# A change to a kernel

A Trainium2 kernel in raw Bass. Each change is traced through the code before it is run; then its result is given, and at the end why.

## The inputs

From the reference program:

~~~python
D_MODEL = 1024
BATCH = 1
SEQ = 256
DEPTH = 2
N_EVEN = (DEPTH + 1) // 2
N_ODD = DEPTH // 2
RMS_EPS = 1e-6
SSM_GROUP = 16
SSM_GROUPS = D_MODEL // SSM_GROUP
SSM_STATE = 64
SSM_CHUNK = 128
DT_MIN = 1e-3
DT_MAX = 1e-1
MLA_HEADS = 16
MLA_NOPE = 64
MLA_ROPE = 32
MLA_V = 64
MLA_QK = MLA_NOPE + MLA_ROPE
MLA_Q_RANK = 384
MLA_KV_RANK = 256
ROPE_THETA = 10000.0
Q_BLOCK = 128
FFN_DIM = 2816
N_EXPERTS = 8
TOP_K = 2
EXPERT_DIM = 1792
kernel_name = 'hybrid_s5_mla_moe_sandwich_adaln'
~~~

The reference program's inputs, by name, type and shape:

~~~text
x: float32 [1, 256, 1024]
c: float32 [1, 1024]
positions: int32 [1, 256]
norm_g: float32 [2, 4, 1024]
w_ada: float32 [2, 1024, 6144]
b_ada: float32 [2, 6144]
ssm_a_re: float32 [1, 64, 64]
ssm_a_im: float32 [1, 64, 64]
ssm_log_dt: float32 [1, 64]
ssm_b_re: float32 [1, 64, 64, 16]
ssm_b_im: float32 [1, 64, 64, 16]
ssm_c_re: float32 [1, 64, 16, 64]
ssm_c_im: float32 [1, 64, 16, 64]
ssm_d: float32 [1, 1024]
ssm_w_glu: float32 [1, 1024, 2048]
ffn_w_in: float32 [1, 1024, 5632]
ffn_w_out: float32 [1, 2816, 1024]
mla_w_in: float32 [1, 1024, 672]
mla_q_norm: float32 [1, 384]
mla_kv_norm: float32 [1, 256]
mla_w_uq: float32 [1, 384, 1536]
mla_w_ukv: float32 [1, 256, 2048]
mla_w_o: float32 [1, 1024, 1024]
moe_w_router: float32 [1, 1024, 8]
moe_b_router: float32 [1, 8]
moe_w_in: float32 [1, 8, 1024, 3584]
moe_w_out: float32 [1, 8, 1792, 1024]
~~~

## The kernel

This version passes the check below. Parts that the changes do not touch are left out, as marked.

~~~python
import math
from contextlib import ExitStack
import numpy as np
import concourse.bass as bass
from concourse import mybir
F32, F32R, I32, U32 = mybir.dt.float32, mybir.dt.float32r, mybir.dt.int32, mybir.dt.uint32
ALU, ACT, AX = mybir.AluOpType, mybir.ActivationFunctionType, mybir.AxisListType
P = 128
D = 1024
DT = D // P
SEQ = 256
TT = SEQ // P
EPS = 1e-6
# ... lines 14 to 21 stand in the diff
QK = NOPE + ROPE
QR, KR = 384, 256
PROJ = QR + KR + ROPE
HALF = ROPE // 2
SCALE = QK ** -0.5
NEG = -1e30
RING = 6
# ... lines 29 to 32 left out
TWO_PI_2 = float(np.float32(round((2 * math.pi - TWO_PI_1) * 2 ** 21) / 2 ** 21))
TWO_PI_3 = float(np.float32(2 * math.pi - TWO_PI_1 - TWO_PI_2))
INV_2PI = float(np.float32(1 / (2 * math.pi)))
# ... lines 36 to 39 left out
def raw_stream():
# ... lines 41 to 43 left out
    ada = list(range(24, 48))
# ... lines 45 to 73 left out
def program(nc, x_in, c_in, pos_in, norm_g, w_ada, b_ada, a_re, a_im, log_dt, b_re, b_im, c_re, c_im, d_in,
# ... lines 75 to 77 left out
    with ctx:
        KB = 1024
        BASE = 16512
        def at(name, shape, kb, dtype=F32):
            return nc.alloc_sbuf_tensor_at(name, shape, dtype, offset=BASE + int(kb * KB))
# ... lines 83 to 85 left out
            return nc.dram_tensor(name, shape, F32, kind="Internal").ap()
        RAW = at("raw", [P, RING, UNIT], 0)
        HI = at("w_hi", [P, RING, UNIT], 48, F32R)
        LO = at("w_lo", [P, RING, UNIT], 96, F32R)
        O = at("s5_out_map", [P, 2, GI, L + 1, GH], 48)
# ... lines 91 to 114 stand in the diff
        AROWS = at("a_rows", [96, 2, NS], 139.5)
        LDT = at("ldt_rows", [96, 2], 140)
        AT = at("a_t", [P, 96], 140.5)
        X = at("x", [P, TT, D], 144)
        TOK = at("tok", [P, TT, D], 152)
# ... lines 120 to 122 left out
        JUNK = at("junk", [P, 2, D], 176)
        JUNK0 = at("junk0", [P, 2, D], 188)
# ... lines 125 to 132 left out
        MROW = at("mod_rows", [4, 2, 256], 198)
# ... lines 134 to 144 left out
        PB = at("probs", [P, 2, 384], 196)
# ... lines 146 to 153 left out
        YACC = at("y_acc", [P, TT, D], 184)
# ... lines 155 to 173 left out
        IDENT = at("ident", [P, P], kc)
        VEC = at("vec_t", [P, 88], kc + .5)
        MOD = at("mod_t", [P, NSEC, DT], kc + .875)
        CS = at("rope_cs", [P, 2, TT, HALF], kc + 1.25)
        ST = at("stats", [P, 32], kc + 1.5)
# ... lines 179 to 183 left out
        PS = ctx.enter_context(nc.psum_tensor("ps", [P, 8, 512], F32))
# ... lines 185 to 196 left out
        EPSC = at("eps_c", [P, 1], kc + 3.125 + .1875)
        WSL = at("slot_w", [P, 1], kc + 3.125 + .28125)
        CNT = nc.alloc_sbuf_tensor_at("expert_counts", [P, 16], I32, offset=BASE + int((kc + 3.125 + .3125) * KB))
        INVF = at("inv_freq", [P, HALF], kc + 3.125 + .21875)
        scr_u = scratch("scr_u", [D, L, NJ])
        scr_y = scratch("scr_y", [D, L, NJ])
        scr_gate = scratch("scr_gate", [4, D])
        scr_x = scratch("scr_x", [SEQ, D])
        raw_in = [sem(f"raw_in{i}") for i in range(RING)]
# ... lines 206 to 208 left out
        def sems(text):
            return [sem(n) for n in text.split()]
        ada_used, hi_done, lo_done, unit_used = sems("ada_used hi_done lo_done unit_used")
        at_ok, ident_ok, iota_ok, rows_in, a_in, bn_in, cn_in, x_ld, pos_ld = sems(
            "at_ok ident_ok iota_ok rows_in a_in bn_in cn_in x_ld pos_ld")
        vec_ps, vec_ok, ldt_ok, at_ps, ct_ps, ct_ok, cact_ok, cb_ok = sems(
# ... lines 215 to 226 stand in the diff
        x_out, p_sb, p_rt, p_nrm, p_ps, p_f32, p_hi, p_lo = sems(
            "x_out p_sb p_rt p_nrm p_ps p_f32 p_hi p_lo")
        cs_arg, cs_ok, q_sb, q_rope, k_rope, kf_ok, vv_ok = sems(
            "cs_arg cs_ok q_sb q_rope k_rope kf_ok vv_ok")
        qk_ps, qk_sb, s_mm, s_max, e_ok, pn_ok, pt_ps, pt_sb, o_mm, o_hi, o_lo = sems(
            "qk_ps qk_sb s_mm s_max e_ok pn_ok pt_ps pt_sb o_mm o_hi o_lo")
        rc_in, tri_ok, lgt_mm, lgt_sb, lg_ps, td_ok, te_ok, msk_ok, pos_ps, hot_ok, ovf_ok = sems(
            "rc_in tri_ok lgt_mm lgt_sb lg_ps td_ok te_ok msk_ok pos_ps hot_ok ovf_ok")
        g_mm, g_f32, g_hi, g_lo, e_silu, e_prod, t_ps, t_hi, t_lo, pt1_ps, pt1_sb, ysb_ok, sc_mm, acc_ok = sems(
            "g_mm g_f32 g_hi g_lo e_silu e_prod t_ps t_hi t_lo pt1_ps pt1_sb ysb_ok sc_mm acc_ok")
        v_in = [sem(f"v_in{i}") for i in range(2)]
        v_used, v_hot, v_gps, v_x, v_gu, v_silu, v_prod, v_tps, v_t, v_y, v_sc, v_acc = sems(
            "v_used v_hot v_gps v_x v_gu v_silu v_prod v_tps v_t v_y v_sc v_acc")
        out_done = sem("out_done")
        def most_crowded(eng):
            eng.wait_ge(ovf_ok, 1)
# ... lines 243 to 252 left out
        def link(eng, s, box, ins):
            box[0] += 1
            ins.then_inc(s, 1)
            eng.wait_ge(s, box[0])
        block = ctx.enter_context(nc.Block())
        def wait_raw(eng, r):
            eng.wait_ge(raw_in[r % RING], RAW_COUNT[r])
        def step_piece(kind, s, w_in2, w_out2):
            if kind == "C":
                return "p (k n) -> p k n", dict(k=2), w_out2[s * FB:(s + 1) * FB, :].rearrange("(k p) n -> p k n", p=P)
            half = "AB".index(kind)
            src = w_in2.rearrange("(k p) (g n) -> p k g n", p=P, g=2)
# ... lines 265 to 301 left out
        def wait_raw_moe(eng, i, m):
            if isinstance(i, int):
                return wait_raw(eng, RAW_OF_W[moe_at(i, m)])
            r = RAW_OF_W[moe_at(1, m)]
            grows = RAW_COUNT[r + 6 * MSTEPS] - RAW_COUNT[r]
            eng.wait_ge(raw_in[r % RING], i * grows + (RAW_COUNT[r] - grows))
        def moe_loop(eng, pair):
            pair(0, True, False)
# ... lines 310 to 340 stand in the diff
            for src in (norm_g.rearrange("l i (t p) -> (l i t) p", p=P), d_in.rearrange("(t p) -> t p", p=P),
                        c_in.rearrange("a (t p) -> (a t) p", p=P), q_norm.rearrange("(t p) -> t p", p=P),
                        kv_norm.rearrange("(t p) -> t p", p=P)):
# ... lines 344 to 349 stand in the diff
                dst = dst.rearrange(form, **dims) if dims else dst
                for g in range(dims.get("g", 1)):
                    part = (dst[:, :, g, :], src[:, :, g, :]) if "g" in dims else (dst, src)
                    sp.dma_start(*part).then_inc(raw_in[slot], 16)
            looped = 6 * MSTEPS - 1
            for r, (kind, n) in enumerate(STREAM[:RAW_OF_W[V_MOE + looped]]):
                if r == RAW_OF_W[RING]:
                    sp.wait_ge(y2_ok, 4)
                    for tau in range(1, L, 2):
# ... lines 359 to 369 stand in the diff
                    src = w_ada[s // 6, 2 * kk * P:2 * (kk + 1) * P, (s % 6) * D:(s % 6 + 1) * D]
                    sp.dma_start(RAW[:, slot, :].rearrange("p (k n) -> p k n", k=2),
                                 src.rearrange("(k p) n -> p k n", p=P)).then_inc(raw_in[slot], 16)
                else:
                    load(slot, n)
            with sp.Fori(1, NE // 2) as i:
                for m in range(-1, looped):
                    sp.wait_ge(lo_done, moe_at(i, m - RING + 1))
                    slot = (RAW_OF_W[V_MOE] + m) % RING
                    tau, q = divmod(m + 1, 3)
                    j, s = divmod(tau - q // 2, MSTEPS)
                    if q < 2:
                        src = moe_in[bass.ds(i * 2 + j, 1), :, :].rearrange("o (k p) (g n) -> p (o k) g n", p=P, g=2)
                        dst = RAW[:, slot, :].rearrange("p (k g n) -> p k g n", k=4, g=2)
                        for g in range(2):
                            sp.dma_start(dst[:, :, g, :], src[:, 4 * q:4 * q + 4, g, s * FB:(s + 1) * FB])\
                                .then_inc(raw_in[slot], 16)
                    else:
                        src = moe_out[bass.ds(i * 2 + j, 1), s * FB:(s + 1) * FB, :].rearrange("o (k p) n -> p (o k) n", p=P)
                        sp.dma_start(RAW[:, slot, :].rearrange("p (k n) -> p k n", k=2), src).then_inc(raw_in[slot], 16)
            sp.wait_ge(lo_done, V_ALL - RING)
            load(RAW_OF_W[V_ALL - 1] % RING, V_ALL - 1)
            def pass_weights(e, k):
                w_e = moe_in[bass.ds(e, 1), :, :].rearrange("o (k p) (g n) -> p (o k) g n", p=P, g=2)
                wo_e = moe_out[bass.ds(e, 1), :, :].rearrange("o (s k p) n -> s p (o k) n", k=2, p=P)
                for s in range(MSTEPS):
                    if s == 0:
                        sp.wait_ge(v_hot, k * 3 + 1)
                    elif s >= 2:
                        sp.wait_ge(v_used, k * MSTEPS + s - 1)
# ... lines 400 to 402 left out
                    sp.dma_start(VDN[:, s % 2, :, :], wo_e[s, :, :, :]).then_inc(v_in[s % 2], 16)
            most = most_crowded(sp)
            sp.wait_ge(lo_done, V_ALL)
            second_passes(sp, most, pass_weights)
        def wait_section_free(eng, s):
            if s in GATES:
                eng.wait_ge(gate_out[GATES.index(s)], 16)
            else:
                eng.wait_ge(mod_ok, sum(1 for i in range(s + 1) if i not in GATES))
        @block.gpsimd
        def _(pool):
            chain = [0]
            def link_(ins):
                link(pool, pch, chain, ins)
# ... lines 417 to 419 left out
            for g2 in range(2):
                for c, b in enumerate((b_re, b_im)):
                    pool.dma_start(BN[g2 * NS:(g2 + 1) * NS, c, :, :],
                                   b[g2 * GI:(g2 + 1) * GI, :, :].rearrange("g p h -> p g h")).then_inc(bn_in, 16)
# ... lines 424 to 429 left out
            pool.memset(EPSC[:, :], EPS).then_inc(iota_ok, 1)
            def section_rows(s):
# ... lines 432 to 434 left out
                pool.dma_start(BROW[:, s % 2, :], b_ada[l, kind * D:(kind + 1) * D].rearrange("(c n) -> c n", c=4))\
                    .then_inc(bias_in[s % 2], 16)
                pool.dma_start(NROW[:, s % 2, :], norm_g[l, 1 if kind == 2 else 3, :].rearrange("(c n) -> c n", c=4))\
                    .then_inc(bias_in[s % 2], 16)
            def gate_store(s):
                pool.wait_ge(mrow_ok, s + 1)
                pool.dma_start(scr_gate[GATES.index(s), :].rearrange("(c n) -> c n", c=4), MROW[:, s % 2, :])\
# ... lines 442 to 458 stand in the diff
            section_rows(5)
            gate_store(5)
            pool.wait_ge(yt_ok, DT)
            pool.wait_ge(gate_out[0], 16)
            pool.dma_start(GROW[:, :], scr_gate[0, :].partition_broadcast(P)).then_inc(gate_in, 16)
            section_rows(6)
            pool.wait_ge(res_ok, TT)
# ... lines 466 to 487 left out
        def _(pe):
            mm, tr = nc.tensor.matmul, nc.tensor.transpose
# ... lines 490 to 500 left out
            tr(PS[:, 2, 0:85], ROWS[0:85, :], IDENT[0:85, 0:85]).then_inc(vec_ps, 1)
            pe.wait_ge(a_in, 48)
            pe.wait_ge(ldt_ok, 1)
            tr(PS[:, 3, 0:96], AROWS[:, :, :].rearrange("a g p -> a (g p)"), IDENT[0:96, 0:96]).then_inc(at_ps, 1)
# ... lines 505 to 511 left out
            def ada(n):
                s, kk = divmod(n, 4)
                wait_raw(pe, RAW_OF_ADA[n])
                if n == 0:
                    pe.wait_ge(cb_ok, 1)
                if kk == 0 and s >= 2 and s not in (6, 7):
                    old = s - 2
                    pe.wait_ge(wide_ok, old + 1)
                    if old not in GATES:
                        pe.wait_ge(mod_ok, sum(1 for i in range(old + 1) if i not in GATES))
                for k in range(2):
                    for c4 in range(4):
                        last = mm(PS[32 * c4:32 * c4 + 32, ada_bank(s), 0:256], CB[:, 2 * kk + k, :],
                                  RAW[:, RAW_OF_ADA[n] % RING, k * D + c4 * 256:k * D + (c4 + 1) * 256],
                                  start=kk == 0 and k == 0, stop=kk == 3 and k == 1)
                last.then_inc(ada_used, 1)
            def mod_columns(s):
                pe.wait_ge(mrow_ok, s + 1)
                for half in range(2):
                    last = mm(PS[:, ada_bank(s), 256 + half:256 + half + 7:2], MROW[0:4, s % 2, half * P:(half + 1) * P],
                              IDENT[0:4, 0:4], start=True, stop=True)
                last.then_inc(mod_ps, 1)
            def r_round(r):
                for c in range(2):
                    n = 2 * r + c
                    pe.wait_ge(rblk_ok, n + 1)
                    if n >= 2:
                        pe.wait_ge(rt_ok, n - 1)
                    for q in range(4):
                        last = tr(PS[:, 6 + c, q * P:(q + 1) * P],
                                  RBLK[:, c, q, :, :].rearrange("p t h -> p (t h)"), IDENT[:, :])
                    last.then_inc(rt_ps, 1)
            def norm(m, src):
                pe.wait_ge(n_tok, TT * (m + 1))
                for r in range(4):
                    if r >= 2:
                        pe.wait_ge(n_f32, DT * m + 2 * (r - 1))
                    for dt in (2 * r, 2 * r + 1):
                        for tt in range(TT):
# ... lines 551 to 612 stand in the diff
                for half in range(2):
                    v = V_GLU + 2 * n + half
                    wait_unit(v)
                    w = unit(v, "p (k n) -> p k n", k=4)
                    for tt in range(TT):
                        for k in range(4):
                            kt = 4 * half + k
                            if n == 0 and tt == 0:
                                pe.wait_ge(zl_ok, kt + 1)
# ... lines 622 to 625 left out
                        elif half == 1:
# ... lines 627 to 667 left out
            pe.wait_ge(res_ok, 2 * TT)
# ... lines 669 to 734 left out
            def head_values(h):
# ... lines 736 to 739 left out
                dst = PS[b * VD:(b + 1) * VD, 6 + pair % 2, 0:SEQ]
# ... lines 741 to 840 left out
            def expert_pair(i, first, last_pair):
                for tau in range(2 * MSTEPS):
# ... lines 843 to 848 left out
                    for half, m in enumerate((a, b)):
                        pe.wait_ge(lo_done, moe_at(i, m) + 1)
                        if s == 0:
                            pe.wait_ge(g_lo, e * 2 + half + 1)
# ... lines 853 to 911 left out
        def _(act):
            chain = [0]
            def link_(ins):
                link(act, ach, chain, ins)
            af, cp = nc.scalar.activation, ACT.Copy
            done = [0]
            def split_to(v_end):
                while done[0] < v_end:
                    v = done[0]
                    slot, w = v % RING, unit_width(v)
                    wait_raw(act, RAW_OF_W[v])
                    if v >= RING:
                        act.wait_ge(unit_used, v - RING + 1)
                    af(HI[:, slot, 0:w], RAW[:, RAW_OF_W[v] % RING, 0:w], cp).then_inc(hi_done, 1)
                    done[0] += 1
            act.dma_start(LDT[64:96, :], log_dt.rearrange("(x g) -> g x", x=2),
                          allow_slow_non_contiguous=True).then_inc(a_in, 16)
            for i, a in enumerate((a_re, a_im)):
                act.dma_start(AROWS[32 * i:32 * i + 32, :, :], a.rearrange("(x g) p -> g x p", x=2)).then_inc(a_in, 16)
            for c, cc in enumerate((c_re, c_im)):
# ... lines 932 to 938 stand in the diff
            af(SM[:, 18, :], SM[:, 1, :], ACT.Exp)
            af(SM[:, 19, :], SM[:, 1, :], ACT.Tanh, scale=0.5)
            af(SM[:, 20, :], SM[:, 1, :], ACT.Exp, scale=float(L)).then_inc(fun_ok, 1)
            act.wait_ge(vec_ok, 1)
# ... lines 943 to 948 stand in the diff
            def wide(s):
                act.wait_ge(ada_used, 4 * (s + 1))
                if s >= 2:
                    act.wait_ge(row_in[s % 2], 16 * (s // 2))
                af(WIDE[:, s % 2, :], PS[:, (4 if s < 6 else 6) + s % 2, 0:256], cp).then_inc(wide_ok, 1)
                act.wait_ge(wide_ok, s + 1)
                if s >= 2:
                    wait_section_free(act, s - 2)
                act.dma_start(MROW[:, s % 2, :], WIDE[0:P:32, s % 2, :]).then_inc(row_in[s % 2], 16)
            def rt_copy(n):
# ... lines 959 to 1004 stand in the diff
                              Y2[GH * tau:GH * (tau + 1), :, :, :].rearrange("p a c j -> p (a c) j")).then_inc(y_out, 16)
            act.dma_start(X[:, :, :], x_in[0].rearrange("(t p) n -> p t n", p=P)).then_inc(x_ld, 16)
            split_to(2)
            act.wait_ge(y_out, 16 * L)
            act.dma_start(YT[:, :, :, :], scr_y.rearrange("(a p) t j -> p a t j", p=P)).then_inc(yt_in, 16)
            split_to(4)
            for dt in range(DT):
                act.wait_ge(yt_ok, dt + 1)
                link_(af(H32[:, dt, :].rearrange("p (j t) -> p t j", t=L), YT[:, dt, :, :], ACT.Gelu_apprx_tanh))
                af(AH[:, dt, :], H32[:, dt, :], cp).then_inc(zh_ok, 1)
# ... lines 1015 to 1025 left out
            def residual_stats(n, pieces):
# ... lines 1027 to 1030 left out
                af(ST[:, 16:18], ST[:, 14:16], ACT.Sqrt, bias=EPSC[:, :], scale=1.0 / D).then_inc(r_rt, 1)
# ... lines 1032 to 1037 left out
            for t in range(FSTEPS):
                va = V_FFN + 3 * t - (1 if t else 0)
                for ft in range(2):
# ... lines 1041 to 1051 left out
                    af(GTH[:, f % 4, :], FP[:, f % 4, :], cp).then_inc(f_hi, 1)
# ... lines 1053 to 1075 left out
            af(ST[:, 6:8], ST[:, 2:4], ACT.Sqrt, bias=EPSC[:, :], scale=1.0 / KR).then_inc(p_rt, 1)
            for i in range(5):
                act.wait_ge(p_f32, i + 1)
                af(CQH[:, i, :], C32[:, i, :], cp).then_inc(p_hi, 1)
# ... lines 1080 to 1090 left out
            for b in range(4):
                kv = PS[:, (6 + b) % 8, :].rearrange("p (h d) -> p h d", h=4)
                af(KF[:, 0, 4 * b:4 * b + 4, 0:NOPE], kv[:, :, 0:NOPE], cp).then_inc(kf_ok, 1)
                af(VV[:, 0, 4 * b:4 * b + 4, :], kv[:, :, NOPE:], cp).then_inc(vv_ok, 1)
            split_to(V_MLA + 12)
            for i in range(H + 3):
# ... lines 1097 to 1102 left out
                if 0 <= h < H:
                    b = h % 2
                    act.wait_ge(s_max, h + 1)
                    for tt in range(TT):
                        pr = PB[:, b, 0:P] if tt == 0 else PB[:, b, P:]
                        last = af(pr, pr, ACT.Exp, bias=ST[:, 4 + 2 * b + tt:5 + 2 * b + tt], scale=SCALE,
                                  accum_out=ST[:, 8 + 2 * b + tt:9 + 2 * b + tt])
# ... lines 1110 to 1130 left out
            def gather_columns(e, b, r, first=False):
# ... lines 1132 to 1134 left out
                for q in range(4):
                    scale, shift = MOD[:, 10, 4 * r + q:4 * r + q + 1], MOD[:, 9, 4 * r + q:4 * r + q + 1]
# ... lines 1137 to 1141 left out
            def weighted_rows(e, b, first, last_expert):
# ... lines 1143 to 1147 left out
                af(YSB[:, :], PS[:, 2 * b:2 * b + 2, :].rearrange("p a n -> p (a n)"), cp,
                   scale=WSL[:, 0:1]).then_inc(ysb_ok, 1)
# ... lines 1150 to 1212 left out
            act.wait_ge(u_out, 16 * DT)
            act.wait_ge(y_out, 16 * L)
# ... lines 1215 to 1218 left out
        def _(dve):
            chain = [0]
            v_ = nc.vector
            def link_(ins):
                link(dve, dch, chain, ins)
            tt_, ts_, stt = v_.tensor_tensor, v_.tensor_scalar, v_.scalar_tensor_tensor
# ... lines 1225 to 1233 left out
            def cmul(out, x, y, t):
# ... lines 1235 to 1239 left out
                ins = tt_(out[1], out[1], t[1], ALU.add)
# ... lines 1241 to 1254 left out
            v_.tensor_copy(AROWS[64:96, :, :], LDT[64:96, :].unsqueeze(2).broadcast_to([32, 2, NS])).then_inc(ldt_ok, 1)
# ... lines 1256 to 1265 left out
            dve.wait_ge(dt_ok, 1)
            tt_(sm(1), are, sm(0), ALU.mult).then_inc(tre_ok, 1)
# ... lines 1268 to 1272 left out
            reduce_angle(sm(6, 2), sm(11, 2), sm(26, 2), 0.25).then_inc(ang_ok, 1)
            dve.wait_ge(cact_ok, 1)
            v_.tensor_copy(CB[:, :, :], ST[:, 24:32].unsqueeze(2).broadcast_to([P, DT, 32])).then_inc(cb_ok, 1)
            dve.wait_ge(fun_ok, 2)
# ... lines 1277 to 1290 left out
            tt_(sm(27), sm(27), sm(28), ALU.add)
            link_(tt_(sm(29), sm(29), sm(30), ALU.subtract))
            tt_(sm(31), sm(27), sm(24), ALU.mult)
            link_(tt_(sm(32), sm(29), sm(24), ALU.mult))
            tb = [RTMP[:, i, :].rearrange("p (g h) -> p g h", g=GI) for i in range(2)]
            dve.wait_ge(bn_in, 64)
            fb = [sm(31 + i).unsqueeze(2).broadcast_to([P, GI, GH]) for i in range(2)]
            link_(cmul([BB[:, c, :, :] for c in range(2)], fb, [BN[:, c, :, :] for c in range(2)], tb))
            def pw(t0, t1):
                return [PW[:, c, :, t0:t1] for c in range(2)]
            def tmp(n):
                return [RTMP[:, i, 0:GI * n].rearrange("p (g n) -> p g n", g=GI) for i in range(2)]
            link_(cmul(pw(2, 3), pw(1, 2), pw(1, 2), tmp(1)))
# ... lines 1304 to 1310 stand in the diff
            dve.wait_ge(bb_ok, 1)
            def r_block(r):
                g = slice(4 * r, 4 * r + 4)
                if r:
                    dve.wait_ge(rt_ps, 2 * r)
                sh = [P, 4, L, GH]
                p = [PWR[:, c, g, :].unsqueeze(3).broadcast_to(sh) for c in range(2)]
                b = [BB[:, c, g, :].unsqueeze(2).broadcast_to(sh) for c in range(2)]
                o = [RBLK[:, c, :, :, :] for c in range(2)]
                t = [RTMP[:, i, :].rearrange("p (g t h) -> p g t h", g=4, t=L) for i in range(2)]
                tt_(o[0], p[0], b[0], ALU.mult)
                tt_(t[0], p[1], b[1], ALU.mult)
                tt_(o[1], p[0], b[1], ALU.mult)
                link_(tt_(t[1], p[1], b[0], ALU.mult))
                tt_(o[0], o[0], t[0], ALU.subtract).then_inc(rblk_ok, 1)
                tt_(o[1], o[1], t[1], ALU.add).then_inc(rblk_ok, 1)
            def mod_rows(s):
                dve.wait_ge(row_in[s % 2], 16 * (s // 2 + 1))
                dve.wait_ge(bias_in[s % 2], 32 * (s // 2 + 1))
                rows = MROW[:, s % 2, :]
                if s in GATES:
                    link_(tt_(rows, rows, BROW[:, s % 2, :], ALU.add))
                    tt_(rows, rows, NROW[:, s % 2, :], ALU.mult).then_inc(mrow_ok, 1)
                else:
                    tt_(rows, rows, BROW[:, s % 2, :], ALU.add).then_inc(mrow_ok, 1)
            def mod_columns(s):
                bank = (4 if s < 6 else 6) + s % 2
                n = sum(1 for i in range(s + 1) if i not in GATES)
                dve.wait_ge(mod_ps, n)
                src = PS[:, bank, 256:256 + DT]
                l, kind = divmod(s, 6)
                if kind in (1, 4):
                    w = VEC[:, (4 * l + (0 if kind == 1 else 2)) * DT:(4 * l + (0 if kind == 1 else 2) + 1) * DT]
                    stt(out=MOD[:, s, :], in0=src, scalar=1.0, in1=w, op0=ALU.add, op1=ALU.mult).then_inc(mod_ok, 1)
                else:
                    v_.tensor_copy(MOD[:, s, :], src).then_inc(mod_ok, 1)
            def norm_rows(m, src, dst):
                dve.wait_ge(n_rt, m + 1)
                link_(v_.reciprocal(ST[:, 8:10], ST[:, 6:8]))
                for tt in range(TT):
                    ts_(dst[:, tt, :], src[:, tt, :], ST[:, 8 + tt:9 + tt], None, ALU.mult).then_inc(n_tok, 1)
# ... lines 1352 to 1354 left out
            def norm_columns(m, split=True):
                dve.wait_ge(mod_ok, 2 * (m + 1))
                for dt in range(DT):
                    dve.wait_ge(n_ps, 4 * m + dt // 2 + 1)
                    a, b = columns(m, dt)
                    ts_(H32[:, dt, :], PS[:, 6 + (dt // 2) % 2, (dt % 2) * SEQ:(dt % 2 + 1) * SEQ], a, b, ALU.mult, ALU.add)\
# ... lines 1361 to 1363 left out
                if split:
                    norm_lo(m, DT - 2)
                    norm_lo(m, DT - 1)
            def norm_lo(m, dt):
# ... lines 1368 to 1380 stand in the diff
            mod_columns(1)
            dve.wait_ge(mod_ok, 2)
            for dt in range(DT):
                dve.wait_ge(n_ps, dt // 2 + 1)
# ... lines 1385 to 1396 stand in the diff
            m = 1
            while m < NJ:
                y = [a.unsqueeze(2).broadcast_to([P, GI, m]) for a in z]
                link_(cmul([TAB[:, c, :, m:2 * m] for c in range(2)], [TAB[:, c, :, 0:m] for c in range(2)], y, tmp(m)))
                if 2 * m < NJ:
                    t1, t2 = sm(27), sm(28)
                    tt_(t1, z[0], z[0], ALU.mult)
                    tt_(t2, z[1], z[1], ALU.mult)
                    link_(tt_(nz[1], z[0], z[1], ALU.mult))
                    tt_(nz[0], t1, t2, ALU.subtract)
# ... lines 1407 to 1436 stand in the diff
            tt_(S[:, 0, :, 1:], g0, cos, ALU.mult)
            link_(tt_(t, g1, sin, ALU.mult))
            tt_(S[:, 1, :, 1:], g1, cos, ALU.mult)
            link_(tt_(S[:, 0, :, 1:], S[:, 0, :, 1:], t, ALU.subtract))
            link_(tt_(t, g0, sin, ALU.mult))
            tt_(S[:, 1, :, 1:], S[:, 1, :, 1:], t, ALU.add).then_inc(s_ok, 1)
            mod_rows(4)
            mod_columns(4)
            mod_rows(5)
            split_to(2)
            dve.wait_ge(yt_in, 16)
            for dt in range(DT):
                stt(out=YT[:, dt, :, :], in0=UT[:, dt, :, :], scalar=VEC[:, 64 + dt:65 + dt], in1=YT[:, dt, :, :],
                    op0=ALU.mult, op1=ALU.add).then_inc(yt_ok, 1)
            for dt in range(DT):
                dve.wait_ge(zh_ok, dt + 1)
                tt_(AL[:, dt, :], H32[:, dt, :], AH[:, dt, :].bitcast(F32), ALU.subtract).then_inc(zl_ok, 1)
# ... lines 1454 to 1461 left out
            def residual(n, pieces):
                dve.wait_ge(r_ss, n + 1)
                tt_(ST[:, 14:16], ST[:, 10:14:2], ST[:, 11:14:2], ALU.add).then_inc(r_sum, 1)
# ... lines 1465 to 1471 left out
                for i in range(4):
                    x = X[:, i // 2, (i % 2) * 512:(i % 2 + 1) * 512]
                    last = tt_(x, x, RES[:, i, :], ALU.add)
                    if i % 2:
                        last.then_inc(res_ok, 1)
            dve.wait_ge(x_ld, 32)
# ... lines 1478 to 1480 left out
            for t in range(FSTEPS):
                va = V_FFN + 3 * t - (1 if t else 0)
                for ft in range(2):
# ... lines 1484 to 1492 left out
                    tt_(GTL[:, f % 4, :], FP[:, f % 4, :], GTH[:, f % 4, :].bitcast(F32), ALU.subtract).then_inc(f_lo, 1)
# ... lines 1494 to 1505 left out
            dve.wait_ge(iota_ok, 1)
# ... lines 1507 to 1514 left out
            for tt in range(TT):
                q, kv = PR[:, tt, 0:QR], PR[:, tt, QR:QR + KR]
                ts_(q, q, ST[:, 8 + tt:9 + tt], None, ALU.mult)
                ts_(kv, kv, ST[:, 10 + tt:11 + tt], None, ALU.mult).then_inc(p_nrm, 1)
# ... lines 1519 to 1522 left out
            for i in range(5):
                dve.wait_ge(p_hi, i + 1)
                tt_(CQL[:, i, :], C32[:, i, :], CQH[:, i, :].bitcast(F32), ALU.subtract).then_inc(p_lo, 1)
# ... lines 1526 to 1528 left out
            def rotate(dst, src, tt, n):
                sh = [P, n, HALF]
                cos, sin = [CS[:, i, tt, :].unsqueeze(1).broadcast_to(sh) for i in range(2)]
# ... lines 1532 to 1560 left out
            for i in range(H + 3):
# ... lines 1562 to 1569 left out
                if 0 <= h < H:
# ... lines 1571 to 1574 left out
                    for tt in range(TT):
                        c0, c1 = (0, P) if tt == 0 else (P, 3 * P)
                        last = v_.tensor_tensor_reduce(
                            out=PB[:, b, c0:c1], in0=PS[:, 2 + b, c0:c1], in1=MASK[:, P if tt == 0 else 0:],
                            scale=1.0, scalar=3 * NEG, op0=ALU.add, op1=ALU.max, accum_out=ST[:, 12 + 2 * b + tt:13 + 2 * b + tt])
# ... lines 1580 to 1640 left out
            def add_piece(e, i, first, bank=7):
                tt, dh = divmod(i, 2)
                dst = YACC[:, tt, dh * 512:(dh + 1) * 512]
# ... lines 1644 to 1694 left out
            def second_pass(e, k):
# ... lines 1696 to 1720 left out
                for i in range(4):
                    dst = YACC[:, i // 2, (i % 2) * 512:(i % 2 + 1) * 512]
# ... lines 1723 to 1746 left out
~~~

## The check

Each version is built for the chip and then run in the instruction-level simulator with its race detector on. The run must end, and the outputs must be finite and agree with the reference within bounds. A version can fail by a data race, a semaphore race, a deadlock, NaN or inf, wrong values, a read of memory that it has not written, or a refusal by the build. The simulator fills memory that was never written with NaN and refuses most reads of bytes that still belong to an earlier tile.

## Change 1, to the kernel above

~~~diff
--- before.py
+++ after.py
@@ -14,8 +14,7 @@
 NG, GH, NS, L = 64, 16, 64, 8
 NJ = SEQ // L
 GI = NG // 2
-O_ON_POOL = 6
-Y_ORDER = (0, 2, 1, 3)
+STRIP_ORDER = (0, 2, 1, 3)
 FFN, NE, ED, FB = 2816, 8, 1792, 256
 FSTEPS, MSTEPS = FFN // FB, ED // FB
 H, NOPE, ROPE, VD = 16, 64, 32, 64
@@ -91,24 +90,24 @@
         RT = at("s5_in_map", [P, 2, GI, P], 84)
         M = at("s5_chunk_map", [P, NG, P], 116)
         TAB = at("s5_phase", [P, 2, GI, NJ], 148)
-        G = at("s5_g", [P, 2, GI, NJ], 156)
+        G = at("s5_g", [P, 2, GI, NJ], 84)
         XN0 = at("xn0", [P, TT, D], 156)
-        TMP = at("s5_tmp", [P, 2, GI, NJ], 164)
+        TMP = at("s5_tmp", [P, GI, NJ], 92)
         RTMP = at("s5_rtmp", [P, 2, 512], 164)
         R8T = at("s5_r8", [P, GI, NJ], 168)
-        OTMP = at("s5_otmp", [P, 2, 512], 168)
         S = at("s5_state", [P, 2, GI, NJ], 172)
-        STRIP = at("s5_strip", [P, 16, P], 172)
-        U = at("s5_u", [P, NG, NJ], 180)
+        STRIPS = [at("s5_strip_a", [P, 2, 4, P], 180), at("s5_strip_b", [P, 2, 4, P], 164)]
+        U = at("s5_u", [P, NG, NJ], 156)
         RBLK = at("s5_rblk", [P, 2, 4, L, GH], 180)
         BB = at("s5_bb", [P, 2, GI, GH], 184)
         UT = at("u_t", [P, DT, L, NJ], 188)
+        Y1 = at("s5_y1", [P, 16, P], 164)
         Y2 = at("s5_y2", [P, 16, 4, NJ], 156)
         YT = at("y_t", [P, DT, L, NJ], 152)
         BN = at("b_nat", [P, 2, GI, GH], 116)
         CN = at("c_nat", [P, 2, 4, 2, NS], 120)
-        CT = at("c_t", [P, 2, GI, GH], 124)
-        PW = at("a_pow", [P, 4, GI, L + 1], 128)
+        CT = at("c_t", [P, 2, GI, GH], 172)
+        PW = at("a_pow", [P, 2, GI, L + 1], 176)
         PWR = at("a_pow_rev", [P, 2, GI, L], 132.5)
         SM = at("s5_small", [P, 36, GI], 134.5)
         ROWS = at("param_rows", [96, P], 139)
@@ -215,12 +214,12 @@
             "vec_ps vec_ok ldt_ok at_ps ct_ps ct_ok cact_ok cb_ok")
         wide_ok, mrow_ok, mod_ps, mod_ok, gate_in, mask_ok = sems("wide_ok mrow_ok mod_ps mod_ok gate_in mask_ok")
         dch, ach, pch = sems("dve_chain act_chain pool_chain")
-        dt_ok, tre_ok, ang_ok, fun_ok, pw_ok, bb_ok = sems("dt_ok tre_ok ang_ok fun_ok pw_ok bb_ok")
+        dt_ok, tre_ok, ang_ok, fun_ok, bb_ok = sems("dt_ok tre_ok ang_ok fun_ok bb_ok")
         rblk_ok, rt_ps, rt_ok, o_ok, strip_ps, strip_ok, m_zero, m_in, tab_ok = sems(
             "rblk_ok rt_ps rt_ok o_ok strip_ps strip_ok m_zero m_in tab_ok")
         n_ss, n_rt, n_tok, n_ps, n_f32, n_hi, n_lo = sems("n_ss n_rt n_tok n_ps n_f32 n_hi n_lo")
-        u_out, u_in, v_ps, s_ok, y_ps, y2_ok, y_out, yt_in, yt_ok, zh_ok, zl_ok = sems(
-            "u_out u_in v_ps s_ok y_ps y2_ok y_out yt_in yt_ok zh_ok zl_ok")
+        u_out, u_in, v_ps, s_ok, y_ps, y1_ok, y2_ps, y2_ok, y_out, yt_in, yt_ok, zh_ok, zl_ok = sems(
+            "u_out u_in v_ps s_ok y_ps y1_ok y2_ps y2_ok y_out yt_in yt_ok zh_ok zl_ok")
         glu_mm, sig_ok, glu_ok = sems("glu_mm sig_ok glu_ok")
         r_ss, r_sum, r_rt, res_ok = sems("r_ss r_sum r_rt res_ok")
         f_mm, f_silu, f_prod, f_hi, f_lo = sems("f_mm f_silu f_prod f_hi f_lo")
@@ -310,31 +309,16 @@
             with eng.Fori(1, NE // 2 - 1) as i:
                 pair(i, False, False)
             pair(NE // 2 - 1, False, True)
-        def o_chunk(eng, link_, temps, q):
-            if q is None:
-                lags, sh = slice(L, L + 1), [P, GI, 1, GH]
-                g = slice(0, GI)
-            else:
-                lags, sh = slice(0, L), [P, 4, L, GH]
-                g = slice(4 * q, 4 * q + 4)
-            cr, ci = [CT[:, c, g, :].unsqueeze(2).broadcast_to(sh) for c in range(2)]
-            pw = [PW[:, i, g, lags].unsqueeze(3).broadcast_to(sh) for i in range(4)]
-            dst = [O[:, c, g, lags, :] for c in range(2)]
-            t0, t1 = [t.rearrange("p (g t h) -> p g t h", g=sh[1], t=sh[2]) for t in temps]
-            eng.tensor_tensor(dst[0], cr, pw[0], ALU.mult)
-            eng.tensor_tensor(dst[1], ci, pw[2], ALU.mult)
-            eng.tensor_tensor(t0, ci, pw[3], ALU.mult)
-            link_(eng.tensor_tensor(t1, cr, pw[3], ALU.mult))
-            eng.tensor_tensor(dst[0], dst[0], t0, ALU.add)
-            return eng.tensor_tensor(dst[1], dst[1], t1, ALU.add)
-        def m_blocks(eng, rows):
+        def m_blocks(eng, part, rows):
             eng.wait_ge(m_zero, 1)
-            eng.wait_ge(strip_ok, 4)
+            eng.wait_ge(strip_ok, 2 * part + 2)
+            dst = M[:, :, :].rearrange("p (x y b c) n -> p x y b c n", x=2, y=2, b=4)
             for i in rows:
                 for c4 in range(4):
                     p0 = 32 * c4 + GH * (c4 % 2)
-                    eng.dma_start(M[GH * i:GH * (i + 1), c4:NG:4, GH * i:P], STRIP[p0:p0 + GH, :, 0:(L - i) * GH])\
-                        .then_inc(m_in, 16)
+                    for x in range(2):
+                        eng.dma_start(dst[GH * i:GH * (i + 1), x, part, :, c4, GH * i:P],
+                                      STRIPS[part][p0:p0 + GH, x, :, 0:(L - i) * GH]).then_inc(m_in, 16)
         @block.sync
         def _(sp):
             r0 = 0
@@ -344,6 +328,7 @@
                 n = src.shape[0]
                 sp.dma_start(ROWS[r0:r0 + n, :], src).then_inc(rows_in, 16)
                 r0 += n
+            sp.dma_start(XN0[:, :, :], x_in[0].rearrange("(t p) n -> p t n", p=P)).then_inc(x_ld, 16)
             def load(slot, n):
                 form, dims, src = unit_source(n)
                 dst = RAW[:, slot, 0:unit_width(n)]
@@ -359,11 +344,16 @@
                         sp.dma_start(scr_y.rearrange("(g h) t j -> h t g j", h=GH)[:, tau, :, :],
                                      Y2[GH * tau:GH * (tau + 1), :, :, :].rearrange("p a c j -> p (a c) j"))\
                             .then_inc(y_out, 16)
+                if r == RING + 8:
+                    sp.wait_ge(u_out, 16 * DT)
+                    for tau in range(L):
+                        sp.dma_start(U[GH * tau:GH * (tau + 1), :, :],
+                                     scr_u.rearrange("(g h) t j -> h t g j", h=GH)[:, tau, :, :]).then_inc(u_in, 16)
                 if r >= RING:
                     k0, n0 = STREAM[r - RING]
                     sp.wait_ge(ada_used if k0 == "ada" else lo_done, n0 + 1)
-                if r == RING + 14:
-                    m_blocks(sp, range(0, L, 2))
+                if r in (RING + 16, RING + 20):
+                    m_blocks(sp, (r - RING - 16) // 4, range(0, L, 2))
                 slot = r % RING
                 if kind == "ada":
                     s, kk = divmod(n, 4)
@@ -442,17 +432,7 @@
                     .then_inc(gate_out[GATES.index(s)], 16)
             section_rows(0)
             section_rows(1)
-            pool.wait_ge(pw_ok, 1)
-            pool.wait_ge(ct_ok, 2)
-            temps = [OTMP[:, i, :] for i in range(2)]
-            for q in range(O_ON_POOL):
-                link_(o_chunk(pool, link_, temps, q))
-            o_chunk(pool, link_, temps, None).then_inc(o_ok, 1)
             section_rows(2)
-            pool.wait_ge(o_ok, 2)
-            pool.wait_ge(rblk_ok, GI // 2)
-            pool.wait_ge(tab_ok, 1)
-            pool.memset(M[:, :, :], 0.0).then_inc(m_zero, 1)
             gate_store(2)
             section_rows(3)
             section_rows(4)
@@ -551,62 +531,71 @@
                             last = tr(PS[:, 6 + r % 2, (dt % 2) * SEQ + tt * P:(dt % 2) * SEQ + (tt + 1) * P],
                                       src[:, tt, dt * P:(dt + 1) * P], IDENT[:, :])
                     last.then_inc(n_ps, 1)
+            def strips(n):
+                k = STRIP_ORDER[n]
+                pe.wait_ge(o_ok, (4, 4, 9, 9)[n])
+                if n >= 2:
+                    pe.wait_ge(strip_ok, n - 1)
+                for g in range(16 * k, 16 * k + 16):
+                    g2, gi, c4, gq = g // GI, g % GI, g % 4, g // 4
+                    half = slice(g2 * NS, (g2 + 1) * NS)
+                    for c in range(2):
+                        last = mm(PS[32 * c4:32 * c4 + 32, 6 + n % 2, (gq % 4) * P:(gq % 4 + 1) * P],
+                                  BB[half, c, gi - gi % 2:gi - gi % 2 + 2, :].rearrange("p g h -> p (g h)"),
+                                  O[half, c, gi, 0:L, :].rearrange("p t h -> p (t h)"), start=c == 0, stop=c == 1)
+                last.then_inc(strip_ps, 1)
             for r in range(4):
                 ada(2 * r)
                 ada(2 * r + 1)
                 r_round(r)
+            r_round(4)
             mod_columns(0)
             mod_columns(1)
-            pe.wait_ge(rt_ok, 8)
+            pe.wait_ge(rt_ok, 10)
             norm(0, XN0)
             pe.wait_ge(n_f32, DT)
-            for r in range(4, 8):
+            for r in range(5, 8):
                 r_round(r)
-            for n in range(8, 12):
+            for n in range(8, 16):
                 ada(n)
-            pe.wait_ge(bb_ok, 1)
-            pe.wait_ge(o_ok, 2)
-            for g in range(NG):
-                g2, gi, c4, gq = g // GI, g % GI, g % 4, g // 4
-                half = slice(g2 * NS, (g2 + 1) * NS)
-                for c in range(2):
-                    last = mm(PS[32 * c4:32 * c4 + 32, gq // 4, (gq % 4) * P:(gq % 4 + 1) * P],
-                              BB[half, c, gi - gi % 2:gi - gi % 2 + 2, :].rearrange("p g h -> p (g h)"),
-                              O[half, c, gi, 0:L, :].rearrange("p t h -> p (t h)"), start=c == 0, stop=c == 1)
-                if g % 16 == 15:
-                    last.then_inc(strip_ps, 1)
-            for n in range(12, 16):
-                ada(n)
+            mod_columns(3)
             pe.wait_ge(u_in, 16 * L)
             pe.wait_ge(rt_ok, 16)
-            pe.wait_ge(strip_ok, 4)
             for c in range(2):
                 for gi in range(GI):
                     for g2 in range(2):
                         last = mm(PS[g2 * NS:(g2 + 1) * NS, 2 * c + gi // 16, (gi % 16) * NJ:(gi % 16 + 1) * NJ],
                                   RT[:, c, gi, g2 * NS:(g2 + 1) * NS], U[:, g2 * GI + gi, :], start=True, stop=True)
             last.then_inc(v_ps, 1)
-            mod_columns(3)
-            for n in range(16, 24):
+            pe.wait_ge(bb_ok, 1)
+            strips(0)
+            strips(1)
+            for n in range(16, 20):
                 ada(n)
-            def y_tile(g):
-                return PS[:, g // 16, (g % 16) * NJ:(g % 16 + 1) * NJ]
-            pe.wait_ge(m_in, 16 * 32)
+            strips(2)
+            strips(3)
+            for n in range(20, 24):
+                ada(n)
+            pe.wait_ge(m_in, 16 * 64)
             pe.wait_ge(s_ok, 1)
+            for g in range(NG):
+                g2, gi, c4, gq = g // GI, g % GI, g % 4, g // 4
+                half = slice(g2 * NS, (g2 + 1) * NS)
+                dst = PS[32 * c4:32 * c4 + 32, gq // 4, (gq % 4) * P:(gq % 4 + 1) * P]
+                mm(dst, U[:, g, :], M[:, g, :], start=True, stop=False)
+                for c in range(2):
+                    last = mm(dst, S[half, c, gi, :], O[half, c, gi, 1:L + 1, :].rearrange("p t h -> p (t h)"),
+                              start=False, stop=c == 1)
+                if g % 16 == 15:
+                    last.then_inc(y_ps, 1)
+            mod_columns(4)
             for q in range(4):
-                mm(PS[:, q, :].rearrange("p (a n) -> p a n", a=16), M[96:P, 0, :], M[96:P, 0:16, 0:32], start=True, stop=False)
-            for g in range(NG):
-                mm(y_tile(g), M[:, g, :], U[:, g, :], start=False, stop=False)
-            pe.wait_ge(s_ok, 2)
-            for gi in range(GI):
-                for c in range(2):
-                    for g2 in range(2):
-                        half = slice(g2 * NS, (g2 + 1) * NS)
-                        last = mm(y_tile(g2 * GI + gi), O[half, c, gi, 1:L + 1, :].rearrange("p t h -> p (t h)"),
-                                  S[half, c, gi, :], start=False, stop=c == 1 and gi % 16 == 15)
-                if gi % 16 == 15:
-                    last.then_inc(y_ps, 2)
-            mod_columns(4)
+                pe.wait_ge(y1_ok, q + 1)
+                if q >= 2:
+                    pe.wait_ge(y2_ok, q - 1)
+                for i in range(4):
+                    last = tr(PS[:, 6 + q % 2, i * P:(i + 1) * P], Y1[:, 4 * q + i, :], IDENT[:, :])
+                last.then_inc(y2_ps, 1)
             for n in range(4):
                 if n >= 2:
                     pe.wait_ge(glu_ok, TT * (n - 1))
@@ -932,7 +921,6 @@
                 for x in range(2):
                     act.dma_start(CN[:, c, :, x, :], cc[x * GI:(x + 1) * GI, :, :]
                                   .rearrange("(k g) h p -> (g h) k p", k=4)).then_inc(cn_in, 16)
-            act.dma_start(XN0[:, :, :], x_in[0].rearrange("(t p) n -> p t n", p=P)).then_inc(x_ld, 16)
             act.wait_ge(at_ok, 1)
             af(SM[:, 0, :], AT[:, 64:96], ACT.Exp).then_inc(dt_ok, 1)
             act.wait_ge(tre_ok, 1)
@@ -943,6 +931,17 @@
             af(ST[:, 24:32], VEC[:, 72:80], ACT.Silu).then_inc(cact_ok, 1)
             act.wait_ge(ang_ok, 1)
             af(SM[:, 13:18, :], SM[:, 3:8, :], ACT.Sin).then_inc(fun_ok, 1)
+            def norm_stats(m, src, junk):
+                for tt in range(TT):
+                    if m:
+                        act.wait_ge(res_ok, (m - 1) * TT + tt + 1)
+                    last = af(junk[:, tt, :], src[:, tt, :], ACT.Square, accum_out=ST[:, tt:tt + 1])
+                last.then_inc(n_ss, 1)
+                act.wait_ge(n_ss, m + 1)
+                af(ST[:, 6:8], ST[:, 0:2], ACT.Sqrt, bias=EPSC[:, :], scale=1.0 / D).then_inc(n_rt, 1)
+            act.wait_ge(x_ld, 16)
+            act.wait_ge(iota_ok, 1)
+            norm_stats(0, XN0, JUNK0)
             for c in range(2):
                 act.wait_ge(ct_ps, c + 1)
                 af(CT[:, c, :, :].rearrange("p g h -> p (g h)"), PS[:, c, :], cp).then_inc(ct_ok, 1)
@@ -959,46 +958,43 @@
                 act.wait_ge(rt_ps, n + 1)
                 af(RT[:, n % 2, 4 * (n // 2):4 * (n // 2) + 4, :].rearrange("p g s -> p (g s)"), PS[:, 6 + n % 2, :], cp)\
                     .then_inc(rt_ok, 1)
-            def norm_stats(m, src, junk):
-                for tt in range(TT):
-                    if m:
-                        act.wait_ge(res_ok, (m - 1) * TT + tt + 1)
-                    last = af(junk[:, tt, :], src[:, tt, :], ACT.Square, accum_out=ST[:, tt:tt + 1])
-                last.then_inc(n_ss, 1)
-                act.wait_ge(n_ss, m + 1)
-                af(ST[:, 6:8], ST[:, 0:2], ACT.Sqrt, bias=EPSC[:, :], scale=1.0 / D).then_inc(n_rt, 1)
             def norm_hi(m):
                 for dt in range(DT):
                     act.wait_ge(n_f32, DT * m + dt + 1)
                     af(AH[:, dt, :], H32[:, dt, :], cp).then_inc(n_hi, 1)
-            act.wait_ge(x_ld, 16)
-            act.wait_ge(iota_ok, 1)
-            norm_stats(0, XN0, JUNK0)
-            for n in range(8):
+            def strip_copies(part):
+                for n in (2 * part, 2 * part + 1):
+                    act.wait_ge(strip_ps, n + 1)
+                    af(STRIPS[part][:, n % 2, :, :].rearrange("p a n -> p (a n)"), PS[:, 6 + n % 2, :], cp).then_inc(strip_ok, 1)
+            for n in range(10):
                 rt_copy(n)
                 if n == 3:
                     wide(0)
-            wide(1)
+                if n == 7:
+                    wide(1)
             for dt in range(DT):
                 act.wait_ge(n_f32, dt + 1)
                 act.dma_start(scr_u.rearrange("(a p) t j -> p a t j", p=P)[:, dt, :, :], UT[:, dt, :, :]).then_inc(u_out, 16)
-            for n in range(8, 16):
+            for n in range(10, 16):
                 rt_copy(n)
             wide(2)
+            act.wait_ge(tab_ok, 1)
+            for g in range(0, NG, 16):
+                last = af(M[:, g:g + 16, :], IDENT[:, :].unsqueeze(1).broadcast_to([P, 16, P]), cp, scale=0.0)
+            last.then_inc(m_zero, 1)
+            wide(3)
+            strip_copies(0)
+            m_blocks(act, 0, range(1, L, 2))
+            wide(4)
+            strip_copies(1)
+            m_blocks(act, 1, range(1, L, 2))
+            wide(5)
             for q in range(4):
-                act.wait_ge(strip_ps, q + 1)
-                af(STRIP[:, 4 * q:4 * q + 4, :].rearrange("p a n -> p (a n)"), PS[:, q, :], cp).then_inc(strip_ok, 1)
-            act.wait_ge(u_out, 16 * DT)
-            for tau in range(L):
-                act.dma_start(U[GH * tau:GH * (tau + 1), :, :], scr_u.rearrange("(g h) t j -> h t g j", h=GH)[:, tau, :, :])\
-                    .then_inc(u_in, 16)
-            m_blocks(act, range(1, L, 2))
-            wide(3)
-            wide(4)
-            wide(5)
-            for n, q in enumerate(Y_ORDER):
-                act.wait_ge(y_ps, n + 1)
-                af(Y2[:, 4 * q:4 * q + 4, :, :].rearrange("p a c j -> p (a c j)"), PS[:, q, :], cp).then_inc(y2_ok, 1)
+                act.wait_ge(y_ps, q + 1)
+                af(Y1[:, 4 * q:4 * q + 4, :].rearrange("p a n -> p (a n)"), PS[:, q, :], cp).then_inc(y1_ok, 1)
+            for q in range(4):
+                act.wait_ge(y2_ps, q + 1)
+                af(Y2[:, 4 * q:4 * q + 4, :, :].rearrange("p a c j -> p (a c j)"), PS[:, 6 + q % 2, :], cp).then_inc(y2_ok, 1)
             act.wait_ge(y2_ok, 4)
             for tau in range(0, L, 2):
                 act.dma_start(scr_y.rearrange("(g h) t j -> h t g j", h=GH)[:, tau, :, :],
@@ -1304,7 +1300,6 @@
             for m in (2, 4):
                 y = [a.broadcast_to([P, GI, m]) for a in pw(m, m + 1)]
                 link_(cmul(pw(m + 1, 2 * m + 1), pw(1, m + 1), y, tmp(m)))
-            ts_(PW[:, 2:4, :, :], PW[:, 0:2, :, :], -1.0, None, ALU.mult).then_inc(pw_ok, 1)
             for t in range(L):
                 last = v_.tensor_copy(PWR[:, :, :, t], PW[:, 0:2, :, L - 1 - t])
             last.then_inc(bb_ok, 1)
@@ -1368,13 +1363,23 @@
                 dve.wait_ge(n_hi, DT * (m - 1) + dt + 1)
                 tt_(AL[:, dt, :], H32[:, dt, :], AH[:, dt, :].bitcast(F32), ALU.subtract).then_inc(n_lo, 1)
             def o_part(q):
-                dve.wait_ge(ct_ok, 2)
-                return o_chunk(v_, link_, [RTMP[:, i, :] for i in range(2)], q)
+                if q is None:
+                    lags, sh, g = slice(L, L + 1), [P, GI, 1, GH], slice(0, GI)
+                else:
+                    lags, sh, g = slice(0, L), [P, 4, L, GH], slice(4 * q, 4 * q + 4)
+                cr, ci = [CT[:, c, g, :].unsqueeze(2).broadcast_to(sh) for c in range(2)]
+                pr, pi = [PW[:, c, g, lags].unsqueeze(3).broadcast_to(sh) for c in range(2)]
+                dst = [O[:, c, g, lags, :] for c in range(2)]
+                t0, t1 = [RTMP[:, c, :].rearrange("p (g t h) -> p g t h", g=sh[1], t=sh[2]) for c in range(2)]
+                tt_(dst[0], cr, pr, ALU.mult)
+                tt_(dst[1], ci, pr, ALU.mult)
+                tt_(t0, ci, pi, ALU.mult)
+                link_(tt_(t1, cr, pi, ALU.mult))
+                tt_(dst[0], dst[0], t0, ALU.subtract)
+                link_(stt(out=dst[1], in0=dst[1], scalar=-1.0, in1=t1, op0=ALU.mult, op1=ALU.subtract))
             norm_rows(0, XN0, XN0)
-            for r in range(4):
+            for r in range(5):
                 r_block(r)
-            dve.wait_ge(rblk_ok, 8)
-            link_(o_part(O_ON_POOL))
             mod_rows(0)
             mod_rows(1)
             mod_columns(0)
@@ -1385,12 +1390,10 @@
                 a, b = columns(0, dt)
                 src = PS[:, 6 + (dt // 2) % 2, (dt % 2) * SEQ:(dt % 2 + 1) * SEQ].rearrange("p (j t) -> p t j", t=L)
                 ts_(UT[:, dt, :, :], src, a, b, ALU.mult, ALU.add).then_inc(n_f32, 1)
-            r_block(4)
-            dve.wait_ge(rblk_ok, 10)
-            link_(o_part(O_ON_POOL + 1))
-            v_.memset(TAB[:, 0, :, 0:1], 1.0).then_inc(o_ok, 1)
             for r in range(5, 8):
                 r_block(r)
+            dve.wait_ge(rblk_ok, 16)
+            v_.memset(TAB[:, 0, :, 0:1], 1.0)
             link_(v_.memset(TAB[:, 1, :, 0:1], 0.0))
             z = [sm(17), sm(15)]
             nz = [sm(33), sm(34)]
@@ -1407,30 +1410,31 @@
                     link_(ts_(nz[1], nz[1], 2.0, None, ALU.mult))
                     z, nz = nz, z
                 m *= 2
-            dve.wait_ge(o_ok, 2)
             v_.memset(R8T[:, :, 0:1], 0.0)
             v_.tensor_copy(R8T[:, :, 1:], sm(20).unsqueeze(2).broadcast_to([P, GI, NJ - 1])).then_inc(tab_ok, 1)
             dve.wait_ge(tab_ok, 1)
             mod_rows(2)
             mod_rows(3)
             mod_columns(3)
+            dve.wait_ge(ct_ok, 2)
+            for q in [*range(GI // 4), None]:
+                o_part(q)
+                v_.memset(TAB[:, 1, :, 0:1], 0.0).then_inc(o_ok, 1)
             dve.wait_ge(v_ps, 1)
             cos, sin = TAB[:, 0, :, :], TAB[:, 1, :, :]
             vv = [PS[:, 2 * c:2 * c + 2, :].rearrange("p b (g j) -> p (b g) j", j=NJ) for c in range(2)]
-            t = TMP[:, 0, :, :]
+            t = TMP[:, :, :]
             tt_(G[:, 0, :, :], vv[0], cos, ALU.mult)
             link_(tt_(t, vv[1], sin, ALU.mult))
             tt_(G[:, 1, :, :], vv[1], cos, ALU.mult)
             link_(tt_(G[:, 0, :, :], G[:, 0, :, :], t, ALU.add))
-            ins = tt_(t, vv[0], sin, ALU.mult)
-            ins.then_inc(s_ok, 1)
-            dve.wait_ge(s_ok, 1)
+            link_(tt_(t, vv[0], sin, ALU.mult))
             link_(tt_(G[:, 1, :, :], G[:, 1, :, :], t, ALU.subtract))
             flat = lambda a: a.rearrange("p g j -> p (g j)")
             for c in range(2):
                 last = v_.tensor_tensor_scan(flat(G[:, c, :, :]), flat(R8T[:, :, :]), flat(G[:, c, :, :]), 0.0, ALU.mult, ALU.add)
             link_(last)
-            dve.wait_ge(m_in, 16 * 32)
+            dve.wait_ge(m_in, 16 * 64)
             v_.memset(S[:, :, :, 0:1], 0.0)
             g0, g1 = [G[:, c, :, 0:NJ - 1] for c in range(2)]
             cos, sin, t = cos[:, :, 0:NJ - 1], sin[:, :, 0:NJ - 1], t[:, :, 0:NJ - 1]
~~~

### Trace

1. The diff, hunk by hunk.
 - Constants: `O_ON_POOL` and `Y_ORDER` go; `STRIP_ORDER` arrives.
 - Layout (KB): G 84-92, TMP 92-96, STRIPS 180-184 and 164-168, U 156-164, Y1 164-172, CT 172-176, PW 176-178.25.
 - Semaphores: `pw_ok` goes; `y1_ok` and `y2_ps` arrive.
 - Helpers: `o_chunk` goes. `m_blocks` gains `part` and an x loop, on `m_in`.
 - SP: loads XN0 (`x_ld`), loads U at r=14, and runs `m_blocks` at r=22 and r=26.
 - Pool: its O work and the M memset go.
 - PE: `strips` on banks 6/7, a fifth early `r_round`, y with operands swapped, then transposes through banks 6/7; waits on `m_in` at 16*64.
 - ACT: earlier `norm_stats`, M zeroing, strip copies, Y1 and Y2 copies.
 - DVE: all nine O parts; G and TMP at new addresses; `m_in` wait at 16*64.

2. XN0 and U share 156-164. Could U land before XN0 is finished with? SP runs `sp.wait_ge(u_out, 16 * DT)`. Those stores follow `n_f32`, which follows `n_ps`, the last transposes of XN0. ACT's Square reads precede `n_rt`. The chain is complete.

3. Can SP block at r=14? By then loads 0..13 are issued, if the left-out stream begins with ada 0..23. `u_out` needs ada 0..7, five r_rounds, mod columns 0 and 1, and the norm. ACT does wide(0) after n=3 (ada_used 4) and wide(1) after n=7 (ada_used 8). Both counts are reached before the matching `rt_ps`, so nothing circular appears.

4. The fifth round: DVE `r_block(4)` waits `rt_ps` 8, given by `r_round(3)`. PE `r_round(4)` uses rblk_ok 9 and 10. `pe.wait_ge(rt_ok, 10)` frees banks 6 and 7 for the norm. `r_block(5)` waits `rt_ps` 10, which also orders its RTMP reuse.

5. M is now zeroed by ACT: Copy of IDENT with scale 0.0 gives finite zeros. M is 116-148 and covers BN, CN, PWR and SM. Is anything there still live? ACT waits `tab_ok`, issued after R8T reads sm(20). The later DVE readers use CT and PW, which now lie at 172-178.25, outside M. CN was read before `ct_ps`, which ACT waited on.

6. DVE O parts: dst1 = -ci*pr - cr*pi and dst0 = cr*pr - ci*pi, the same signs as before. The `link_` on the final stt orders RTMP and O before each `o_ok` increment. Strips n=0,1 cover k=0 and k=2, both gi 0..15, so four parts suffice; n=2,3 wait 9. Bank reuse: n=2 waits strip_ok 1 (bank 6 copied), n=3 waits 2 (bank 7 copied).

7. STRIPS b lies on RTMP. Its first write follows strip_ps 3, hence o_ok 9, hence the last RTMP read. STRIPS a lies on RBLK, last read by `r_round(7)`, earlier on PE than strips. Both close.

8. G and TMP lie on RT (84-116). DVE writes them after `v_ps`, the last matmul that reads RT. S covers CT and PW, whose last reader is DVE's own linked q=None part. These close.

9. Block mapping: g = 32x + 16y + 4b + c. Part 0 holds k=0 (x=0, y=0) and k=2 (x=1, y=0); part 1 holds k=1 and k=3. Source `STRIPS[part][.., x, :, ..]` is [16, 4, (8-i)*16] and the destination has the same shape. Addresses are right.

10. Count of `m_in`. One call has 4 rows, 4 values of c4 and 2 of x, each `dma_start` ending in `.then_inc(m_in, 16)`: 32 DMAs. There are four calls: SP part 0 (i=0,2,4,6), SP part 1, ACT part 0 (i=1,3,5,7), ACT part 1. The total is 128 DMAs, or 2048. The old code had two calls of 16, or 512, matching its 16*32. The new waits are `pe.wait_ge(m_in, 16 * 64)` and the same on DVE: 1024, half. The factor for x is missing.

11. Does another wait supply the missing half? SP part 0 plus ACT part 0 make exactly 64 DMAs, but ACT part 1 may be in flight before SP part 0 has finished, since each call waits only `m_zero` and `strip_ok`. So different sets of increments from two queues can raise `m_in` to 1024. The Trainium skill's DMA page says completion is not FIFO per issuing engine and that DMAs in flight sharing one semaphore can fill each other's count. PE's other wait there, `s_ok`, comes from DVE, which waited on the same 1024. `strip_ok` orders only the issue. Nothing orders the part 1 blocks before the y matmuls.

12. Consequence: `mm(dst, U[:, g, :], M[:, g, :], ...)` reads groups 16..31 and 48..63, whose blocks come from part 1, while those DMAs may still be writing M. This is also a data race on M. Before that read, both `m_in` waits have been met by an undetermined subset of increments.

13. Remaining places. In y, each group's start, accumulate and stop complete before the next group in the same bank and quadrant, so cleared bits hurt nothing. Banks 0-3 were read by DVE before `s_ok`. Y1 covers STRIPS b and R8T: R8T is finished by `s_ok`, but STRIPS b may still be read by part 1 DMAs, another effect of the short wait. Y2 on U follows all y matmuls. Transposes q=2,3 wait y2_ok 1 and 2. ada 16 needs wide_ok 3 and ada 20 needs mod_ok 3, both supplied earlier. SP at r=22 needs ada_used 17 and strip_ok 2, both reachable. No deadlock appears.

14. Weighing: the one fault is the `m_in` threshold, 1024 against 2048 from two queues. The ambiguous wait is met first, before the unordered M read that follows. The forecast is a semaphore race on `m_in`, with the data race on M as the close alternative report.

Verdict before the run: it fails with a semaphore race (chance of passing: 4 in 100).

### Result

The version failed with a data race.

~~~text
RaceCondition: Single-core race (core 0)
READ(s5_phase_55) without proper synchronization with prior op WRITE(s5_phase_55) which is DVE instruction #263, but this READ is only synchronized with DVE instructions through #262.
Prior Instruction I-9594 : DVE Memset wait:S[dve_chain]>=80 out=[dt.float32@s5_phase_55_set+1024:[[2048, 128], [32, 32]]] mode=Const constant=0  update:S[o_ok]++1
Current Instruction I-9597 : DVE TensorTensor out=[dt.float32@s5_tmp_58_set:[[1024, 128], [1, 1024]]] in=[dt.float32@ps_set+1024:[[4096, 128], [1, 1024]], dt.float32@s5_phase_55_set+1024:[[2048, 128], [1, 1024]]] op=AluOpType.mult  update:S[dve_chain]++1
~~~

## Trying a fix

The message names DVE Memset #263, which zeroes column 0 of `TAB[:, 1, :, :]` and raises only `o_ok`. The `link_` in `o_part` covers the `stt` before it, through #262. After the ninth, q=None pass, DVE waits only for `v_ps`; then `tt_(t, vv[1], sin, ALU.mult)` reads that column, and it is still being written. The changed loop put its signalling memset after the link. DVE must wait for all nine `o_ok` increments before it reads `TAB`; one wait after the loop does this, since the next pass's links cover each earlier memset. The same slip of an incomplete wait stands in `m_in`: four `m_blocks` calls of 4 × 4 × 2 DMAs raise it to 16 × 128, while PE and DVE wait for 16 × 64. Both need the full count.

~~~diff
--- before.py
+++ after.py
@@ -577,5 +577,5 @@
             for n in range(20, 24):
                 ada(n)
-            pe.wait_ge(m_in, 16 * 64)
+            pe.wait_ge(m_in, 16 * 128)
             pe.wait_ge(s_ok, 1)
             for g in range(NG):
@@ -1422,4 +1422,5 @@
                 v_.memset(TAB[:, 1, :, 0:1], 0.0).then_inc(o_ok, 1)
             dve.wait_ge(v_ps, 1)
+            dve.wait_ge(o_ok, GI // 4 + 1)
             cos, sin = TAB[:, 0, :, :], TAB[:, 1, :, :]
             vv = [PS[:, 2 * c:2 * c + 2, :].rearrange("p b (g j) -> p (b g) j", j=NJ) for c in range(2)]
@@ -1435,5 +1436,5 @@
                 last = v_.tensor_tensor_scan(flat(G[:, c, :, :]), flat(R8T[:, :, :]), flat(G[:, c, :, :]), 0.0, ALU.mult, ALU.add)
             link_(last)
-            dve.wait_ge(m_in, 16 * 64)
+            dve.wait_ge(m_in, 16 * 128)
             v_.memset(S[:, :, :, 0:1], 0.0)
             g0, g1 = [G[:, c, :, 0:NJ - 1] for c in range(2)]
~~~

`o_ok` rises once in each of nine passes, all earlier in DVE order, so the new wait is reachable and covers memset #263. The `m_in` total is 128 DMAs; SP's second call needs `ada_used` 21 and `strip_ok` 4, and neither depends on anything behind the `m_in` waits, so no cycle arises. The full count also protects `STRIPS` b from the Y1 copies. Left-out waits and a further hidden race remain the risk, which keeps the chance short of certain. Chance of passing: 83 in 100.

The patched version passed the check.

The pass confirms the three edits together; it was not run on a chip. No run tested the `m_in` edits alone. The patch orders memset #263 before the `sin` read, and on PE it makes the `y` matmuls wait for every block of `M`. It keeps the redundant memset, and its `o_ok` wait also holds back the `cos` multiply. "it is still being written" should read may be. "Both need the full count" holds for DVE only while it keeps an `m_in` wait: left at 16 * 64, that wait could be met by different sets of increments, because the uncounted ones are ordered neither after the wait nor after the counted ones. No data needs a wait there any more. It guarded `S` over the old `STRIP`, but `STRIPS` lies elsewhere, so removing it was the other choice. Raised, it makes the `S` writes follow all the `M` loads, an order that PE's reads of `M` need and the `S` writes do not.

## Why change 1 failed

The deciding rule comes from the message: on DVE, a write and a later read of the same bytes need a completion wait or an explicit drain between them. The Trainium skill's VectorE page agrees that the DRAIN does not make a same-engine read-after-write safe.

Before the change, linked DVE instructions followed the `TAB` memset that carried `o_ok`, and their waits covered it.

For this pair only the checker objects. An earlier linked memset had already put 0.0 in those cells, and the `cmul` writes start at column `m >= 1`, so a stale read would return 0.0 too. This is read from the code, not run on a chip.

The trace in hindsight. Step 6 stopped short. Its sentence "The `link_` on the final stt orders RTMP and O before each `o_ok` increment" is true, but the step did not check the increment's carrier, which was a new write to `TAB`. Step 1 did not list that memset, and no step asked who reads `TAB` afterwards.

Step 14 was false in calling the `m_in` threshold the one fault, and its forecast of a semaphore race was wrong: on DVE the `sin` read comes before the `m_in` wait, and the report on that read ended the run.

The count in step 10 holds. The failing run stopped before it could judge that fault, and the patched version, which waits for all 128 DMAs, passed with both repairs in place. The runs therefore do not show which report the short count would have brought.

To carry over. When an added instruction merely carries a semaphore increment, treat its output as a real write: find the next access to those bytes, even on the same Vector queue, and the wait that covers the carrier itself rather than the instruction before it.
